# A change to a kernel

A Trainium2 kernel in Tile. Each change is traced through the code before it is run; then its result is given, and at the end why.

## The inputs

From the reference program:

~~~python
D_MODEL = 1024
BATCH = 1
SEQ = 1024
DEPTH = 1
NSA_HEADS = 8
NSA_KV_GROUPS = 2
NSA_HPG = NSA_HEADS // NSA_KV_GROUPS
NSA_HEAD_DIM = 64
N_NSA_BRANCH = 3
CMP_LEN = 32
CMP_STRIDE = 16
CMP_HIDDEN = 128
SLC_LEN = 64
SLC_TOPK = 16
WINDOW = 512
Q_BLOCK = 128
FORCE_SCORE = 1.0e4
GLA_HEADS = 4
GLA_DK = 64
GLA_DV = 128
GLA_GATE_RANK = 16
GLA_GATE_TAU = 16.0
GLA_CHUNK = 64
ROPE_THETA = 500000.0
ROPE_DIM = NSA_HEAD_DIM // 4
D_FF = (8 * D_MODEL + 3 * 256 - 1) // (3 * 256) * 256
EPS = 1e-6
NEG_INF = -1e30
NSA_Q_COLS = NSA_HEADS * NSA_HEAD_DIM
NSA_KV_COLS = N_NSA_BRANCH * 2 * NSA_KV_GROUPS * NSA_HEAD_DIM
NSA_GATE_COLS = NSA_HEADS * N_NSA_BRANCH
GLA_QK_COLS = GLA_HEADS * GLA_DK
GLA_V_COLS = GLA_HEADS * GLA_DV
MERGE_COLS = 2 * D_MODEL
IN_COLS = NSA_Q_COLS + NSA_KV_COLS + NSA_GATE_COLS + 2 * GLA_QK_COLS + 2 * GLA_V_COLS + GLA_GATE_RANK + MERGE_COLS
kernel_name = 'hybrid_nsa_gla_gated_merge_block'
_drawn_inputs = setup_inputs
def setup_inputs(seed: int = 0) -> dict:
    key = jax.random.key(seed)
    ks = jax.random.split(key, 20)
    L = DEPTH
    def nrm(k, shape, scale):
        return jax.random.normal(k, shape, jnp.float32) * scale
    flat_blk = CMP_LEN * NSA_HEAD_DIM
    return {
        'x': nrm(ks[0], (BATCH, SEQ, D_MODEL), 1.0),
        'norm_mix': 1.0 + nrm(ks[1], (L, D_MODEL), 0.02),
        'w_in': nrm(ks[2], (L, D_MODEL, IN_COLS), D_MODEL ** -0.5),
        'cmp_pe_k': nrm(ks[3], (L, CMP_LEN, NSA_HEAD_DIM), 0.1),
        'cmp_pe_v': nrm(ks[4], (L, CMP_LEN, NSA_HEAD_DIM), 0.1),
        'cmp_k_w1': nrm(ks[5], (L, flat_blk, CMP_HIDDEN), flat_blk ** -0.5),
        'cmp_k_w2': nrm(ks[6], (L, CMP_HIDDEN, NSA_HEAD_DIM), CMP_HIDDEN ** -0.5),
        'cmp_v_w1': nrm(ks[7], (L, flat_blk, CMP_HIDDEN), flat_blk ** -0.5),
        'cmp_v_w2': nrm(ks[8], (L, CMP_HIDDEN, NSA_HEAD_DIM), CMP_HIDDEN ** -0.5),
        'gla_gate_w2': nrm(ks[9], (L, GLA_GATE_RANK, GLA_QK_COLS), GLA_GATE_RANK ** -0.5),
        'gla_gate_b': nrm(ks[10], (L, GLA_QK_COLS), 0.1),
        'gla_norm': 1.0 + nrm(ks[11], (L, GLA_DV), 0.02),
        'w_up_nsa': nrm(ks[12], (L, NSA_Q_COLS, D_MODEL), NSA_Q_COLS ** -0.5),
        'w_up_gla': nrm(ks[13], (L, GLA_V_COLS, D_MODEL), GLA_V_COLS ** -0.5),
        'w_out': nrm(ks[14], (L, D_MODEL, D_MODEL), D_MODEL ** -0.5),
        'norm_ffn': 1.0 + nrm(ks[15], (L, D_MODEL), 0.02),
        'w_ffn_gate': nrm(ks[16], (L, D_MODEL, D_FF), D_MODEL ** -0.5),
        'w_ffn_up': nrm(ks[17], (L, D_MODEL, D_FF), D_MODEL ** -0.5),
        'w_ffn_down': nrm(ks[18], (L, D_FF, D_MODEL), D_FF ** -0.5),
        'norm_final': 1.0 + nrm(ks[19], (D_MODEL,), 0.02),
    }
def setup_inputs(seed=0):
    import zlib
    import numpy as np
    out = dict(_drawn_inputs(seed))
    spreads = {}
    factors = {'norm_mix': 3.578,
     'cmp_pe_k': 8.0,
     'cmp_pe_v': 20.92,
     'gla_gate_b': 3.536,
     'gla_norm': 7.603,
     'norm_ffn': 11.771,
     'norm_final': 8.021}
    for name, (base, spread) in spreads.items():
        noise = np.random.default_rng([zlib.crc32(name.encode()), seed]).standard_normal(out[name].shape)
        drawn = base * np.exp(spread * noise) if base else spread * noise
        out[name] = jnp.asarray(drawn.astype(out[name].dtype))
    for name, factor in factors.items():
        out[name] = (out[name] * factor).astype(out[name].dtype)
    return out
~~~

## The kernel

This version passes the check below. Parts that the changes do not touch are left out, as marked.

~~~python
from collections import deque
from contextlib import ExitStack
import numpy as np
import concourse.bass as bass
import concourse.tile as tile
from concourse import mybir
from concourse._compat import with_exitstack
F32 = mybir.dt.float32
F32R = mybir.dt.float32r
BF = mybir.dt.bfloat16
U8 = mybir.dt.uint8
AF = mybir.ActivationFunctionType
OP = mybir.AluOpType
AX = mybir.AxisListType.X
T, D, DFF = 1024, 1024, 2816
NK, NB, NF, NM = D // 128, T // 128, DFF // 128, D // 128
HD, HPG, NG, WIN = 64, 4, 2, 512
NCMP, CLEN, CSTRIDE = 63, 32, 16
GH, GDV = 4, 128
LEVELS = (64, 32, 16, 8, 4, 2, 1)
NLV = len(LEVELS)
EPS = 1e-6
NEG = -1e30
# ... lines 24 to 29 stand in the diff
NCONST = CMW + 320
def constants():
    c = np.zeros((128, NCONST), np.float32)
    r = np.arange(128)[:, None]
    j = np.arange(128)[None, :]
    c[:, CI:CI + 128] = r == j
# ... lines 36 to 44 left out
    late, edge = np.where(j <= r, 0.0, NEG), np.where(j > r, 0.0, NEG)
# ... lines 46 to 64 left out
class Fill:
    def __init__(self):
        self.q, self.credit = deque(), 0.0
    def add(self, items):
        self.q.extend(items)
    def run(self, ns):
        self.credit += ns
        while self.q and self.credit > 0:
            cost, fn = self.q.popleft()
# ... lines 74 to 77 left out
    def cost(self):
        return sum(c for c, _ in self.q)
    def flush(self):
        while self.q:
            self.q.popleft()[1]()
        self.credit = 0.0
# ... lines 84 to 89 left out
class Plan:
    def __init__(self, brs, fill, unit):
        self.fill, self.unit = fill, unit
# ... lines 93 to 98 left out
        self.prep = deque()
# ... lines 100 to 112 left out
        self.prep = deque((g, i, n - k) for g, i, k in self.prep)
# ... lines 114 to 116 left out
    def prepare(self):
        u = self.prep.popleft()[:2]
        self.unit(*u)
        t = self.on("D", self.t, 600.0)
        t = self.on("P", t, 2300.0)
        t = self.on("A", t + COPIED, 600.0)
        self.known[u] = self.on("P", t, 1300.0)
    def score_at(self):
        if not self.scores:
            return None
        b, fn, n = self.scores[0]
# ... lines 128 to 130 left out
        held = 0 if b.br == 0 else 1
# ... lines 132 to 134 left out
    def score(self):
        b, fn, n = self.scores.popleft()
        fn()
        w = 64 if b.br == 0 else 128 * b.nkb
        if b.br == 0:
            cost = 540.0
        else:
            cost = n * 2 * max(107.0, w / 2.4)
# ... lines 143 to 152 left out
        b.ready = max(b.ready or 0.0, t + LAT)
# ... lines 154 to 161 left out
    def turn(self):
        b, fn, n, last = self.turns.popleft()
# ... lines 164 to 173 left out
    def value_at(self):
        if not self.pend:
            return None
        t, _, _, b, _ = self.pend[0]
        return max(t, self.o) if b.br == 0 and b.j == 0 else t
    def value(self):
        _, later, n, b, last = self.pend.popleft()
# ... lines 181 to 205 left out
def layer_kernel(ctx, tc, a, outT):
    nc = tc.nc
    V, S, P, PE, SP = nc.vector, nc.scalar, nc.gpsimd, nc.tensor, nc.sync
    cst = ctx.enter_context(tc.tile_pool(name="cst", bufs=1))
    edge = ctx.enter_context(tc.tile_pool(name="edge", bufs=1, side="right"))
    edge.tile([128, 120], F32, name="edge")
    dr = ctx.enter_context(tc.tile_pool(name="dr", bufs=1, space=bass.MemoryType.DRAM))
    wpool = tc.alloc_tile_pool(name="wp", bufs=1)
# ... lines 214 to 218 left out
    def psum(nm, **tags):
        if "open" in banks:
            banks["open"].close()
        banks["open"] = ExitStack()
        banks["pool"] = banks["open"].enter_context(
            tc.tile_pool(name=nm, bufs=1, space=bass.MemoryType.PSUM, reuse_waits="tile"))
        banks["tags"] = tags
    def bank(tag, n=512):
        return banks["pool"].tile([128, n], F32, name=tag, bufs=banks["tags"][tag])
    ctx.callback(lambda: banks["open"].close())
    ctx.enter_context(tc.manual_schedule(engines={mybir.EngineType.PE}))
# ... lines 230 to 233 left out
    def ps_o():
        return bank("o")
    def ps_d():
        return bank("d")
    def ps_m():
        return bank("m")
    psum("pp1", m=2, t=3, o=2, d=1)
    def big(nm, dt=F32, shape=(1024,)):
        return sb.tile([128, *shape], dt, name=nm, tag="c", bufs=NBIG)
    def prob(nm, dt=F32, shape=(1024,)):
        return sb.tile([128, *shape], dt, name=nm, tag="p", bufs=4)
    def row(nm, dt=F32, shape=(1024,)):
        return rows.tile([128, *shape], dt, name=nm, tag="h", bufs=2 * NK)
    def mid(nm, dt=F32, shape=(512,)):
        return cur["pool"].tile([128, *shape], dt, name=nm, tag=cur["tag"], bufs=cur["bufs"])
    def small(nm, dt=F32, shape=(256,)):
        return sb.tile([128, *shape], dt, name=nm, tag="e", bufs=NSMALL)
    def tiny(nm, n, bufs=2):
        return sb.tile([128, n], F32, name=nm, bufs=bufs)
    def f(ap):
        return ap.bitcast(F32)
    def hs(hf):
        return slice(512 * hf, 512 * (hf + 1))
    def bs(b):
        return slice(128 * b, 128 * (b + 1))
# ... lines 259 to 262 left out
    onesr = cst.tile([128, 128], F32R, name="onesr")
# ... lines 264 to 267 left out
    gains = cst.tile([128, 3, NK], F32, name="gains")
# ... lines 269 to 284 left out
    def part(src, wh, wl, eng=None, wf=None, dma=SP.dma_start):
        n = src.shape[1]
        wf = (wpool.tile([128, 512], F32, name="wf", bufs=3) if wf is None else wf)[:, :n]
# ... lines 288 to 290 left out
    def raw_half(src, o, dma=SP.dma_start):
        n = min(4, src.shape[1] - o)
        wf = wpool.tile([128, 512], F32, name="wf", bufs=3)[:, :128 * n]
# ... lines 294 to 296 left out
        wh = wpool.tile([128, 4, 128], F32R, name="wh", bufs=3)
        wl = wpool.tile([128, 4, 128], F32R, name="wl", bufs=3)
# ... lines 299 to 302 left out
    def half_weights(src, o, dma=SP.dma_start):
        return half_parts(*raw_half(src, o, dma))
    def three(ps, wh, wl, xh, xl, first, last):
        PE.matmul(ps, wh, xh, start=first, stop=False)
        PE.matmul(ps, wh, xl, start=False, stop=False)
        PE.matmul(ps, wl, xh, start=False, stop=last)
    def dense(jobs, two=True, per=1, ready=None):
        w, out = dict(ready or {}), []
        todo = deque((n, o) for n, job in enumerate(jobs) for o in range(0, job[0].shape[1], 4) if (n, o) not in w)
        raw = deque()
# ... lines 313 to 316 left out
        def load():
            if not raw:
                fetch()
            if raw:
                at, t = raw.popleft()
                w[at] = half_parts(*t)
            fetch()
# ... lines 324 to 338 left out
    def products(getw, bank, xh, xl, w0, evac, fine=False):
# ... lines 340 to 360 left out
    def rms_root(st, n, denom, r, tmp=None):
        v, q = [t[:, :n] for t in tmp or (tiny("nv", 32), tiny("nq", 32))]
        S.activation(q, st[:, :n], AF.Ln, scale=1.0 / denom, bias=eps)
        V.tensor_scalar(v, st[:, :n], -0.5 / denom, -0.5 * EPS, op0=OP.mult, op1=OP.add)
        S.activation(q, q, AF.Exp, scale=-0.5)
        V.tensor_mul(v, v, q)
        V.tensor_mul(v, v, q)
        V.scalar_tensor_tensor(r, v, 1.5, q, op0=OP.add, op1=OP.mult)
# ... lines 369 to 389 left out
    def log_sigmoid(out, z, before=None):
# ... lines 391 to 393 left out
        S.activation(out, out, AF.Exp, scale=-1.0)
        S.activation(out, out, AF.Ln, bias=1.0)
        V.scalar_tensor_tensor(out, z, 0.0, out, op0=OP.min, op1=OP.subtract)
# ... lines 397 to 408 left out
    rbc = cst.tile([128, 1024], F32, name="rbc")
    rtok = mcst.tile([128, NB], F32, name="rtok")
    ssq = big("ssq")
    def load(dst, src, fn=None):
        tc.keep_in_program_order(fn() if fn else SP.dma_start(dst, src))
# ... lines 414 to 416 left out
        xf, wf = big("xf"), mid("ws")[:, :384]
        th, tl = row("hh", F32R), row("hl", F32R)
        wh, wl = wh2[:, k % 2, :384], wl2[:, k % 2, :384]
# ... lines 420 to 447 left out
    first = {(0, o): half_weights(a["w_t"][3], o, load) for o in (0, 4)}
# ... lines 449 to 452 left out
    def scaled(dst, ps, hf, s=None):
# ... lines 454 to 462 left out
        wh, wl = w0[k]
        for hf in range(2):
# ... lines 465 to 473 left out
    for hf in range(2):
# ... lines 475 to 487 left out
    def proj(evac, bank=ps_m, fine=False):
        def make(getw):
            out = []
            for hf in range(2):
                out += products(getw, bank, hhf[hf], hlf[hf], 0,
                                lambda p, hf=hf: evac(p, hf), fine)
            return out
        return make
    fill = Fill()
# ... lines 497 to 527 left out
            def fn():
                if g == 0:
                    d["ph"] = ps_m()
                dst = d["ph"][0:63, bs(g)]
                for j in range(16):
                    PE.matmul(dst, d["s"][g][:, 2 * j:2 * j + 993:16], d["w1"][j // 8][:, j % 8, :],
                              start=g + j == 0, stop=False)
                if g == 1:
                    for h in range(NG):
                        PE.matmul(d["ph"][0:63, bs(h)], ones[:, 0:63], d["b"], start=False, stop=h == NG - 1)
                    x, sg = d["h"], d["e"] = small("hx"), small("hs")
                    V.tensor_copy(x[0:63], d["ph"][0:63, :256])
                    log_sigmoid(sg[0:63], x[0:63])
                    S.activation(sg[0:63], sg[0:63], AF.Exp)
                    V.tensor_mul(x[0:63], x[0:63], sg[0:63])
# ... lines 543 to 595 left out
        def load(k):
            if k % per == 0:
                t["w"] = big("th", F32R), big("tl", F32R)
            o = (k % per) * ncol
            wh, wl = [w[:, o:o + ncol] for w in t["w"]]
            part(src[:, k, :], wh, wl, wf=mid("wt") if ncol > NA else None)
            parts.append((wh, wl))
        return [(0.0, lambda k=k: [load(k), load(k + 1)]) for k in range(0, NK, 2)], parts
    def token_proj(parts, ncol, evac, after={}):
# ... lines 605 to 614 left out
    j0, h0, t0, s0 = compress_job(0)
    j1, h1, t1, s1 = compress_job(1)
    lb, wb = token_weights(a["w_b"], 512, 2)
    work = dense([(a["w_t"][3], proj(lambda p, hf: scaled(kg[hf][:, 1, :], p, hf))), j0, key_job(0), j1, key_job(1)], ready=first)
# ... lines 619 to 628 left out
        src = ps[:, :256].rearrange("p (a d) -> p a d", a=4)
        S.activation(hi, src, AF.Copy, scale=rt)
        V.scalar_tensor_tensor(lo, src, rt, f(hi), op0=OP.mult, op1=OP.subtract)
# ... lines 632 to 634 left out
        S.activation(t, ps, AF.Copy, scale=rt)
# ... lines 636 to 643 left out
        ps = ps_t()
# ... lines 645 to 650 left out
        ps = ps_d()
# ... lines 652 to 670 left out
        ps = ps_o()
# ... lines 672 to 713 left out
        ps = ps_t()
        for j in range(2):
            PE.matmul(ps[:, 256 * j:256 * (j + 1)], d["k"][:, j, :], QZ[c % 2][:, :, j, :], start=True, stop=True)
        V.tensor_mul(d["at"].rearrange("p j o t -> p (j o) t"), ps.rearrange("p (m t) -> p m t", m=GH),
                     ident[:, None, :].to_broadcast([128, GH, 128]))
# ... lines 719 to 721 left out
        ps = ps_t()
# ... lines 723 to 744 left out
        ps = ps_o()
# ... lines 746 to 751 left out
        ps = ps_o()
# ... lines 753 to 760 left out
    after = {2: [lambda: turn_rank(0)], 3: [lambda: decay(0)], 4: [lambda: turn_rank(1)],
             5: [lambda: decay(1), lambda: gla_prep(0)]}
    token_proj(wa, NA, evac_a, after)
    gate = gz
    S.activation(gate, gz, AF.Exp, scale=-1.0)
    V.tensor_scalar(gate, gate, 1.0, None, op0=OP.add)
# ... lines 767 to 796 left out
    def gate_job(j, bank=ps_m, fine=False):
        def evac(p, hf):
            t = mid("zt")
            V.tensor_mul(t, p, rbc[:, hs(hf)])
            SP.dma_start(zd[j, :, hs(hf)], t)
# ... lines 802 to 807 left out
    for cost in gla_stream():
# ... lines 809 to 813 left out
        def evac(p, hf):
            t, e = TZ[h, hf][:, 1, :], mid("ze")
            V.tensor_mul(t, p, rbc[:, hs(hf)])
            log_sigmoid(e, t)
            S.activation(e, e, AF.Exp)
            P.tensor_tensor(t, t, e, OP.mult)
            gated_in.add((h, hf))
        return a["w_t"][12 + h], proj(evac)
    def squares(h, hf):
        tz, sq = prob("tz", shape=(2, 512)), mid("sq")
        TZ[h, hf] = tz
        SP.dma_start(tz[:, 0, :], obd[:, h, hs(hf)])
        qh, ql = mid("qh", F32R), mid("ql", F32R)
        S.activation(sq, tz[:, 0, :], AF.Square)
        S.activation(qh, sq, AF.Copy)
        P.tensor_tensor(ql, sq, f(qh), OP.subtract)
        return tz, qh, ql
    fill.add(dense([r_job(0), r_job(1), r_job(2), query_job(1, 0), r_job(3), query_job(1, 1)]))
    pieces = [(h, hf) for h in range(GH) for hf in range(2)]
    ahead = [squares(*pieces[0])]
    for n, (h, hf) in enumerate(pieces):
        if n + 1 < len(pieces):
            ahead.append(squares(*pieces[n + 1]))
        while (h, hf) not in gated_in:
# ... lines 838 to 840 left out
        ps = ps_t()
        for i, t in enumerate(parts):
            PE.matmul(ps, meanr, t, start=i == 0, stop=i == 1)
        nv, nq = mid("nv"), mid("nq")
        S.activation(nq, ps, AF.Ln, scale=-1.0, bias=eps)
        S.activation(nq, nq, AF.Exp, scale=-0.5)
        S.activation(nv, nq, AF.Square, scale=float(np.sqrt(0.5)))
        V.scalar_tensor_tensor(nv, ps, EPS, nv, op0=OP.subtract, op1=OP.mult)
        V.scalar_tensor_tensor(nq, nv, 1.5, nq, op0=OP.add, op1=OP.mult)
        t = tz[:, 0, :]
        V.scalar_tensor_tensor(t, t, ggain, nq, op0=OP.mult, op1=OP.mult)
# ... lines 852 to 895 left out
    class Branch:
        def __init__(self, g, i, j, br):
            self.g, self.i, self.j, self.br = g, i, j, br
            self.p = [None, None]
            if br == 0:
                self.nkb = 1
            else:
                self.k0 = 0 if br == 1 else max(0, i - 4)
                self.nkb = i + 1 - self.k0
# ... lines 905 to 928 left out
        def products(self, par, s, w, parts):
            d = UN[self.g, self.i]
            kk = ks[self.br - 1][self.g]
            for o, n in parts:
                dst = s[:, o:o + n]
                kv = kk[:, 128 * self.k0 + o:128 * self.k0 + o + n]
                PE.matmul(dst, d["qs"][par][:, 0, self.j, :], kv, start=True, stop=False)
                PE.matmul(dst, d["qs"][par][:, 1, self.j, :], kv, start=False, stop=True)
# ... lines 937 to 997 left out
        def turn(self, kb, n):
# ... lines 999 to 1003 left out
            def later():
                last = self.br == 2 and kb + n == self.nkb and self.j == 1
# ... lines 1006 to 1035 left out
    def up_job(m):
        def make(getw):
            def evac(p, hf):
                t = mid("zt")
                S.activation(t, p, AF.Copy)
                SP.dma_start(ud[m, :, hs(hf)], t)
            out = []
            for hf in range(2):
                out += products(getw, ps_fill, [t[:, hs(hf)] for t in obh], [t[:, hs(hf)] for t in obl], 0,
                                lambda p, hf=hf: evac(p, hf), True)
            return out
        return a["w_up"][m][:, 0:4, :], make
    early = {}
    fill.add([(0.0, lambda hf=hf: load_ob(hf, 0)) for hf in range(2)])
# ... lines 1050 to 1080 left out
    halves = deque((m, hf) for m in range(NM) for hf in range(2))
    def fetch():
        if halves:
            m, hf = halves.popleft()
            t = big("zz", shape=(2, 512))
            SP.dma_start(t, zd.rearrange("(a m) p t -> m p a t", a=2)[m][:, :, hs(hf)])
            if m in UP and hf == 0:
                US[m] = prob("u")
                SP.dma_start(US[m], ud[m])
            fetched[m, hf] = t, US.get(m)
    for _ in range(2):
# ... lines 1092 to 1106 stand in the diff
            for hf in range(2):
                def keep_ps(p, hf=hf):
                    ps[hf] = p
                def evac(p, hf=hf):
                    zz, u = fetched.pop((m, hf))
# ... lines 1112 to 1134 stand in the diff
    fa = tc.alloc_tile_pool(name="fa", bufs=1, reuse_waits="tile")
    cur.update(pool=fa, tag="t", bufs=23)
# ... lines 1137 to 1167 stand in the diff
    def two_parts(t):
        h, l = mid("sqh", F32R), mid("sql", F32R)
        tc.keep_in_program_order(S.activation(h, t, AF.Copy))
        tc.keep_in_program_order(P.tensor_tensor(l, t, f(h), OP.subtract))
        return h, l
    def total(st, parts, r):
        for i, t in enumerate(parts):
# ... lines 1175 to 1200 stand in the diff
                fn()
# ... lines 1202 to 1227 stand in the diff
                xh, xl = XB[x, k][:, 0, :], XB[x, k][:, 1, :]
                ps, c = self.ps[bank], slice(128 * k, 128 * k + 128)
                PE.matmul(ps, wh[:, c], xh, start=first and k == 0, stop=False, skip_group_check=not first)
                PE.matmul(ps, wh[:, c], xl, start=False, stop=False, skip_group_check=not first)
                PE.matmul(ps, wl[:, c], xh, start=False, stop=k == MH - 1, skip_group_check=not first)
        def copy(self, nm, bank):
            t = self.s[nm] = mid("sc")
            S.activation(t, self.ps[bank], AF.Copy)
# ... lines 1236 to 1246 stand in the diff
                self.done(self.p, "11", s.pop("1"), None)
            elif what == "copy3A":
                P.tensor_tensor(s["3"], s["3"], s.pop("5"), OP.add)
                self.done(self.p, "22", s.pop("3"), None)
            elif what == "12":
                V.tensor_add(s["2"], ps.pop("C"), s["2"])
                self.done(self.p, "12", s.pop("2"), None)
            elif what == "21":
                self.done(self.p, "21", None, ps.pop("A"))
# ... lines 1256 to 1280 stand in the diff
            t = g
        V.tensor_mul(t, g, t if ps is None else ps)
        U[blk] = t
        d, dma = actd[p], (S if p == NP - 1 else SP).dma_start
        if blk in ("11", "21", "22"):
            dma(d[dict([("11", 0), ("21", 1), ("22", 5)])[blk]], t)
        if "11" in U and "12" in U:
            t1 = U["T1"] = mid("t1")
            V.tensor_sub(t1, U["12"], U.pop("11"))
            dma(d[3], t1)
        if "22" in U and "T1" in U and "T2" not in U:
            t2 = U["T2"] = mid("t2")
            V.tensor_sub(t2, U["22"], U["T1"])
            dma(d[2], t2)
        if "22" in U and "12" in U:
            t3 = U.pop("12")
            P.tensor_tensor(t3, U.pop("22"), t3, OP.subtract)
            dma(d[4], t3)
        if "21" in U and "T2" in U:
            t4 = mid("t4")
            P.tensor_tensor(t4, U.pop("21"), U["T2"], OP.subtract)
            dma(d[6], t4)
            U.clear()
# ... lines 1304 to 1385 stand in the diff
    def first_sum(c):
        st = begun_sums[0, c.start] = ps_m()[:, :c.stop - c.start]
        PE.matmul(st, minus, sums[0][0][:, c], start=True, stop=False)
    minus = fa.tile([128, 128], F32, name="minus", tag="minus", bufs=1)
    V.tensor_scalar(minus, ones, -1.0, None, op0=OP.mult)
    sums = [[], []]
    H = [slice(0, 320), slice(320, 512)]
    def plus(blk, mp, ps, c=slice(0, 512)):
        xv = x1[blk, mp][:, c]
        V.tensor_add(xv, xv, ps[:, c])
    def square(blk, mp, n, add=True, c=slice(0, 512)):
        sq = mid("sq")
        S.activation(sq[:, c], x1[blk, mp][:, c], AF.Square)
        if add and sums[n]:
            V.tensor_add(sums[n][0], sums[n][0], sq)
        else:
            sums[n].append(sq)
    def store(blk, mp, hf, c=slice(0, 512), late=False):
        m = mp + (MH if blk[0] == "2" else 0)
        xv, at = x1[blk, mp][:, c], slice(512 * hf + c.start, 512 * hf + c.stop)
# ... lines 1406 to 1412 stand in the diff
            t = wd[nm, p] = room if (nm, p) == ("21", 0) else fb.tile([128, 512], F32, name="wd", tag="wd" + nm, bufs=NP)
            SP.dma_start(t, a["w_down"][p][int(nm[1]) - 1][int(nm[0]) - 1])
        return wd[nm, p]
# ... lines 1416 to 1430 stand in the diff
            return w12
        if n == 2:
            s2 = load_wd("11", p)
            V.tensor_sub(s2, wd["21", p], s2)
        if n == 4:
            s3 = wd.pop(("21", p))
            V.tensor_sub(wd["11", p], w12, wd["11", p])
# ... lines 1438 to 1441 left out
        V.tensor_sub(t, wd["22", p], wd["11", p])
    def both_halves(p, eng):
        wh, wl = split_w[p] = [fb.tile([128, 512], F32R, name="wd", tag="wd" + nm, bufs=NP) for nm in ("21", "11")]
        split(weight(6, p), wh, wl, eng)
    kept = {}
# ... lines 1447 to 1453 stand in the diff
        xh, xl = x[:, 0, :], x[:, 1, :]
        if h is None:
            wh = wpool.tile([128, 512], F32R, name="wh", bufs=3)
            wl = wpool.tile([128, 512], F32R, name="wl", bufs=3)
            split(weight(n, p), wh, wl, P)
        else:
            if p not in split_w:
                both_halves(p, P)
            wh, wl = split_w[p]
            kept[p] = xh, xl
        split(ar, xh, xl, V)
        return (wh, wl, xh, xl) if h is None else (wh, wl, xh[:, H[0]], xl[:, H[0]])
# ... lines 1466 to 1479 left out
        v, q = [fa.tile([128, 512], F32, name="nv", tag="ws", bufs=4)[:, :w] for _ in range(2)]
        S.activation(q, st, AF.Ln, scale=-1.0 / D, bias=eps)
        S.activation(q, q, AF.Exp, scale=-0.5)
        S.activation(v, q, AF.Square, scale=float(np.sqrt(0.5 / D)))
        V.scalar_tensor_tensor(v, st, D * EPS, v, op0=OP.subtract, op1=OP.mult)
        V.scalar_tensor_tensor(rbc[:, 512 * n + c.start:512 * n + c.stop], v, 1.5, q, op0=OP.add, op1=OP.mult)
    ALL = 4
    BANK = "ABABABA"
    OUT = ("11", "11", "12", "22", "22", "12", "21")
    todo = [(n, p) for n in range(7) for p in range(NP if n < 6 else ALL)]
    todo += [(6, p, h) for h in range(2) for p in range(ALL, NP)]
    ready, ps = deque(), {}
    at = {}
# ... lines 1493 to 1495 left out
        for mp in range(MH):
# ... lines 1497 to 1502 left out
    def finish_half(i, h):
        for mp in range(MH):
# ... lines 1505 to 1508 left out
        for k in range(2 * MH):
            late = h == 0 and k > MH
            when(i + (NP - ALL + 2 if late else 5 + k // 2), store, "12"[k // MH] + "1", k % MH, 0, H[h], late)
    with tc.manual_schedule(engines={mybir.EngineType.SP}):
# ... lines 1513 to 1518 left out
        for i, (n, p, *h) in enumerate(todo):
# ... lines 1520 to 1531 left out
            wh, wl, xh, xl = ready.popleft()
# ... lines 1533 to 1540 left out
            first = n in (0, 1, 3)
# ... lines 1542 to 1588 left out
    o["w_out"] = ktile(g["w_out"][0])
# ... lines 1590 to 1608 left out
~~~

## The check

Each version is built for the chip and then run in the instruction-level simulator with its race detector on. The run must end, and the outputs must be finite and agree with the reference within bounds. A version can fail by a data race, a semaphore race, a deadlock, NaN or inf, wrong values, a read of memory that it has not written, or a refusal by the build. The simulator fills memory that was never written with NaN and refuses most reads of bytes that still belong to an earlier tile. Tile gives a tile its slot at its first write; tiles of one tag take their slots in the order in which the code first writes them, while other ready work may be reordered; a deadlock over slots is found when the kernel is built. The race detector takes semaphore waits and drains, with what follows from them, as order. Queue order serves between TensorE's matmuls and transposes, except in the row-tile case below; on another engine it does not order a compute instruction's write after an earlier compute instruction's read, whatever the distance. It also counts as data races, when nothing orders them, two engines on one PSUM bank and 32-partition quadrant, reads included; two matmuls from different row tiles of one tiling mode into one bank and quadrant; and two Pool instructions in which different Q7 cores both read or both write the same 16 partitions, the cores being counted from each operand's start partition. A wait on an engine's compute instruction covers its earlier compute instructions. Most reads of SBUF or PSUM bytes last written under another tensor's name are refused, padding included.

## Change 1, to the kernel above

~~~diff
--- before.py
+++ after.py
@@ -24,6 +24,7 @@
 ROPE_THETA, ROPE_DIM = 500000.0, 16
 NP, MH = NF // 2, NM // 2
 NA = 296
+NWR = 14
 CI, CTRI, CCMP, CMUL, CLEV = 0, 128, 256, 768, 832
 CMS = CLEV + 64 * NLV
 CMW = CMS + 512
@@ -1092,15 +1093,19 @@
         fetch()
     fill.flush()
     fetch()
-    psum("pp3", m=7, o=1)
-    mg = [[None] * NK for _ in range(2)]
+    psum("pp3", m=8)
+    mg, raw = {}, {}
     merged = []
-    def let_merged(m):
+    def let_merged():
         if merged:
-            za, hf = merged.pop()
-            t = mg[hf][m] = row("mg", F32R, (2, 512))
-            tc.keep_in_program_order(S.activation(t[:, 0, :], za, AF.Copy))
-            V.tensor_tensor(t[:, 1, :], za, f(t[:, 0, :]), OP.subtract)
+            m, hf = merged.pop()
+            r = raw[m]
+            if hf == 0:
+                t = mg[m] = row("mg", F32R, (2, 512))
+                tc.keep_in_program_order(S.activation(t[:, 0, :], r[:, 0, :], AF.Copy))
+                V.tensor_tensor(t[:, 1, :], r[:, 0, :], f(t[:, 0, :]), OP.subtract)
+            elif m < MH:
+                V.tensor_sub(r[:, 0, :], r[:, 1, :], r[:, 0, :])
     def merge_job(m):
         def make(getw):
             out, ps = [], {}
@@ -1112,23 +1117,38 @@
                     za, zb = zz[:, 0, :], zz[:, 1, :]
                     fetch()
                     tc.keep_in_program_order(S.activation(zz, zz, AF.Sigmoid))
-                    let_merged(m - (hf == 0))
+                    let_merged()
+                    if hf == 0:
+                        raw[m] = row("mr", shape=(2, 512))
                     if m in UP:
                         P.tensor_tensor(zb, u[:, hs(hf)], zb, OP.mult)
                     else:
                         V.tensor_mul(zb, ps[hf], zb)
                     V.tensor_mul(za, za, p)
-                    V.tensor_add(za, za, zb)
-                    merged.append((za, hf))
+                    V.tensor_add(raw[m][:, hf, :], za, zb)
+                    merged.append((m, hf))
                     if m == NM - 1 and hf:
                         log_exp()
-                        let_merged(m)
                 if m not in UP:
                     out += products(getw, ps_m, [t[:, hs(hf)] for t in obh], [t[:, hs(hf)] for t in obl], 0, keep_ps)
                 out += products(getw, ps_m, [t[:, hs(hf)] for t in oah], [t[:, hs(hf)] for t in oal], 0 if m in UP else 4, evac)
             return out
         return a["w_up"][m][:, 4 if m in UP else 0:, :], make
-    fill.add(dense([merge_job(m) for m in range(NM)], ready=early))
+    first_w, first_wf = {}, {}
+    def fetch_first(i):
+        first_wf[i] = wpool.tile([128, 512], F32, name="wf", bufs=3)
+        SP.dma_start(first_wf[i], a["w_out"][i][:, 0:4, :].rearrange("p a b -> p (a b)"))
+    def prep_first(i):
+        wh = wpool.tile([128, 512], F32R, name="wh", bufs=3)
+        wl = wpool.tile([128, 512], F32R, name="wl", bufs=3)
+        wf = first_wf.pop(i)
+        S.activation(wh, wf, AF.Copy)
+        P.tensor_tensor(wl, wf, f(wh), OP.subtract)
+        first_w[i] = wh, wl
+    work = dense([merge_job(m) for m in range(NM)], ready=early)
+    for n, fn, i in ((-12, fetch_first, 0), (-11, fetch_first, 1), (-8, prep_first, 0), (-6, prep_first, 1), (-5, fetch_first, 2)):
+        work.insert(len(work) + n, (0.0, lambda fn=fn, i=i: fn(i)))
+    fill.add(work)
     fill.flush()
     sb.release()
     mcst.release()
@@ -1137,31 +1157,9 @@
     x1d = [[dr.tile([128, 512], F32, name="x1d") for _ in range(NM)] for _ in range(2)]
     sacc = [None, None]
     XN = {}
-    last = []
-    def let_last():
-        while last:
-            last.pop(0)()
-    def out_job(hf, m):
-        def make(getw):
-            def evac(p):
-                xv = XN[hf, m] = mid("xn")
-                sq = mid("sacc")
-                SP.dma_start(xv, a["xT"][:, m, hs(hf)])
-                V.tensor_add(xv, p, xv)
-                def squares():
-                    tc.keep_in_program_order(S.activation(sq, xv, AF.Square))
-                    S.dma_start(x1d[hf][m], xv)
-                    if m == 0:
-                        sacc[hf] = sq
-                    else:
-                        V.tensor_add(sacc[hf], sacc[hf], sq)
-                last.append(squares)
-                if m == NM - 1:
-                    let_last()
-            out = products(getw, ps_m, [t[:, 0, :] for t in mg[hf]], [t[:, 1, :] for t in mg[hf]], 0, evac)
-            out[5:5] = [(0.0, let_last)]
-            return out
-        return a["w_out"][m], make
+    def load_x(m, hf):
+        t = XN[m, hf] = mid("xn")
+        SP.dma_start(t, a["xT"][:, m, hs(hf)])
     def split(src, th, tl, eng):
         S.activation(th, src, AF.Copy)
         eng.tensor_tensor(tl, src, f(th), OP.subtract)
@@ -1175,26 +1173,15 @@
             PE.matmul(st, onesr, t, start=i == 0, stop=i == 1)
         rms_root(st, 512, float(D), r, [mid("nv"), mid("nq")])
     XB = {}
-    def normed(hf, m):
-        t = XN[hf, m]
-        V.scalar_tensor_tensor(t, t, gains[:, 1, m:m + 1], rbc[:, hs(hf)], op0=OP.mult, op1=OP.mult)
-        return t
-    def first_block(m):
-        t = XN[0, m]
-        tc.keep_in_program_order(
-            V.scalar_tensor_tensor(t, t, gains[:, 1, m:m + 1], rbc[:, hs(0)], op0=OP.mult, op1=OP.mult))
-        b = XB["11" if m < MH else "21", m % MH] = fa.tile([128, 2, 512], F32R, name="xb", tag="xb", bufs=8)
-        tc.keep_in_program_order(S.activation(b[:, 0, :], t, AF.Copy))
-        tc.keep_in_program_order(V.tensor_tensor(b[:, 1, :], t, f(b[:, 0, :]), OP.subtract))
     class Pair:
         def __init__(self, src, p, done):
             self.src, self.p, self.done = src, p, done
-            self.w, self.ps, self.s, self.kept = {}, {}, {}, {}
+            self.w, self.ps, self.s = {}, {}, {}
         def loads(self):
             self.raw = {}
             def one(i, o):
-                t = self.raw[f"{i + 1}{o + 1}"] = fa.tile([128, 512], F32, name="wr", tag="wr", bufs=8)
-                return SP.dma_start(t, self.src[2 * self.p + i][:, 4 * o:4 * o + 4, :].rearrange("p a b -> p (a b)"))
+                t = self.raw[f"{i + 1}{o + 1}"] = fa.tile([128, 512], F32, name="wr", tag="wr", bufs=NWR)
+                SP.dma_start(t, self.src[2 * self.p + i][:, 4 - 4 * o:8 - 4 * o, :].rearrange("p a b -> p (a b)"))
             return [lambda i=i, o=o: one(i, o) for i in range(2) for o in range(2)]
         def load(self):
             for fn in self.loads():
@@ -1202,26 +1189,19 @@
         def sums(self, nm):
             r = self.raw
             if nm not in r:
-                x, y = dict(S1=("21", "22"), S2=("S1", "11"), S3=("11", "21"), S4=("12", "S2"))[nm]
+                x, y = dict(S1=("21", "22"), S2=("S1", "11"), S3=("21", "11"), S4=("12", "S2"))[nm]
                 x, y = self.sums(x), self.sums(y)
                 t = r[nm] = fa.tile([128, 512], F32, name="ws", tag="ws", bufs=4)
                 V.tensor_tensor(t, x, y, OP.add if nm == "S1" else OP.subtract)
             return r[nm]
-        def early(self, nm):
-            t = fa.tile([128, 2, 512], F32R, name="w8", tag="xT3", bufs=MH)
-            tc.keep_in_program_order(S.activation(t[:, 0, :], self.raw[nm], AF.Copy))
-            tc.keep_in_program_order(P.tensor_tensor(t[:, 1, :], self.raw[nm], f(t[:, 0, :]), OP.subtract))
-            self.kept[nm] = t[:, 0, :], t[:, 1, :]
         def prep(self, step, eng=P):
-            if self.kept:
-                return
             t = self.sums(step[0])
             wh = wpool.tile([128, 512], F32R, name="wh", bufs=3)
             wl = wpool.tile([128, 512], F32R, name="wl", bufs=3)
             split(t, wh, wl, eng)
             self.w = dict(self.w, **{step[0]: (wh, wl)})
         def product(self, nm, x, bank, first, after):
-            wh, wl = self.kept[nm] if self.kept else self.w.pop(nm)
+            wh, wl = self.w.pop(nm)
             if first:
                 self.ps[bank] = ps_m()
             for k in range(MH):
@@ -1236,11 +1216,9 @@
             let_go()
         def after(self, what):
             s, ps = self.s, self.ps
-            if self.kept or what == "21":
+            if what == "21":
                 let_go()
-            if what.startswith("="):
-                self.done(self.p, what[1:], None, ps.pop(what[1:]))
-            elif what.startswith("copy"):
+            if what.startswith("copy"):
                 self.copy(what[4], what[5])
             if what == "11":
                 V.tensor_add(s["1"], ps.pop("B"), s["1"])
@@ -1256,25 +1234,32 @@
     SEVEN = (("11", "11", "A", True, "copy1A"), ("12", "21", "B", True, "11"), ("S2", "T2", "A", False, "copy2A"),
              ("S1", "T1", "C", True, "copy5C"), ("S3", "T3", "A", False, "copy3A"), ("S4", "22", "C", False, "12"),
              ("22", "T4", "A", False, "21"))
-    EIGHT = (("11", "11", "11", True, ""), ("12", "21", "11", False, "=11"), ("21", "11", "21", True, ""),
-             ("22", "21", "21", False, "=21"), ("11", "12", "12", True, ""), ("21", "12", "22", True, ""),
-             ("12", "22", "12", False, "=12"), ("22", "22", "22", False, "=22"))
     actd = [[dr.tile([128, 512], F32, name="actd") for _ in range(7)] for _ in range(NP)]
     G, U = {}, {}
+    def columns(blk):
+        return rbc[:, hs(int(blk[1]) - 1)]
+    waiting = None
     def gated(p, blk, t, ps):
+        if waiting is not None:
+            waiting.append((gated, p, blk, t, ps))
+            return
         if t is None:
             t = mid("g")
+            V.tensor_mul(t, ps, columns(blk))
+        else:
+            V.tensor_mul(t, t, columns(blk))
         G[p, blk] = t
-        if ps is None:
-            held.append(t)
-        else:
-            S.activation(t, ps, AF.Silu)
-    held = []
+        held.append((t, columns(blk)))
+    held = deque()
     def let_go():
         while held:
-            t = held.pop()
+            t, c = held.popleft()
             tc.keep_in_program_order(S.activation(t, t, AF.Silu))
+            tc.keep_in_program_order(P.tensor_tensor(t, t, c, OP.mult))
     def raised(p, blk, t, ps):
+        if waiting is not None:
+            waiting.append((raised, p, blk, t, ps))
+            return
         let_go()
         g = G.pop((p, blk))
         if t is None:
@@ -1304,82 +1289,225 @@
     pairs = []
     for p in range(NP):
         pairs += [Pair(a["w_gate"], p, gated), Pair(a["w_upf"], p, raised)]
-    todo = [(q, s) for n in (0, 4) for q in pairs[:2] for s in EIGHT[n:n + 4]]
-    todo += [(pairs[2], s) for s in EIGHT] + [(q, s) for q in pairs[3:] for s in SEVEN]
+    EARLY = 3
+    todo = [(q, s) for q in pairs[:EARLY] for s in SEVEN[:2]]
+    todo += [(q, s) for q in pairs[:EARLY] for s in SEVEN[2:]] + [(q, s) for q in pairs[EARLY:] for s in SEVEN]
     loads = deque(pairs)
-    def first_loads():
-        out = []
-        for _ in range(2):
-            out += loads.popleft().loads()
-        return out
-    def placed(work, at):
-        for i, cost, fn in sorted(at, key=lambda x: -x[0]):
-            work.insert(i, (cost, fn))
-        return work
-    fill.add(placed(dense([out_job(0, m) for m in range(NM)], False),
-                    [(15 + 6 * n, 0.0, lambda fn=fn: load(None, None, fn)) for n, fn in enumerate(first_loads())] + [(37 + 11 * n, 0.0, lambda nm=nm: pairs[0].early(nm)) for n, nm in enumerate(("11", "12", "21", "22"))]))
-    fill.flush()
-    work = dense([out_job(1, m) for m in range(NM)], False)
-    half_sums = {}
-    fill.add(placed(work, [(11, 0.0, lambda: half_sums.update({0: two_parts(sacc[0])})),
-                           (15, 450.0, lambda: total(ps_o(), half_sums[0], rbc[:, hs(0)]))]
-                    + [(26 + 6 * m, 0.0, lambda m=m: first_block(m)) for m in range(NM)]))
-    fill.flush()
+    class Out:
+        N = (("11", "11", "A"), ("12", "21", "B"), ("S2", "T2", "A"), ("S1", "T1", "B"), ("S3", "T3", "A"),
+             ("S4", "22", "B"), ("22", "T4", "A"))
+        TO = ("11", "11", "12", "22", "22", "12", "21")
+        def __init__(self):
+            self.raw, self.w, self.x, self.ps = {}, {}, {}, {}
+            for k in range(MH):
+                self.x["11", k], self.x["21", k] = mg[k], mg[MH + k]
+                self.raw_x(k)
+        def raw_x(self, k):
+            self.x["T1", k, "r"], self.x["T3", k, "r"] = raw[k][:, 0, :], raw[k][:, 1, :]
+            self.x["T4", k, "r"], self.x["22", k, "r"] = raw[MH + k][:, 0, :], raw[MH + k][:, 1, :]
+        def load(self, nm, m):
+            t = self.raw[nm, m] = fa.tile([128, 512], F32, name="wr", tag="wr", bufs=NWR)
+            i, o = int(nm[0]) - 1, int(nm[1]) - 1
+            SP.dma_start(t, a["w_out"][MH * i + m][:, 4 * o:4 * o + 4, :].rearrange("p a b -> p (a b)"))
+        def sums(self, m, late):
+            r = self.raw
+            if late == 0:
+                t = r["S1", m] = r.pop(("22", m))
+                V.tensor_add(t, t, r["21", m])
+                t = r["S2", m] = fa.tile([128, 512], F32, name="ws", tag="ws", bufs=4)
+                V.tensor_sub(t, r["S1", m], r["11", m])
+            elif late == 1:
+                t = r["S3", m] = r.pop(("21", m))
+                V.tensor_sub(t, r.pop(("11", m)), t)
+            else:
+                t = r["S4", m] = r.pop(("12", m))
+                V.tensor_sub(t, t, r.pop(("S2", m)))
+        def prep(self, i):
+            nm, m = self.N[i // MH][0], i % MH
+            if i in first_w:
+                self.w[i] = first_w.pop(i)
+                return
+            wh = wpool.tile([128, 512], F32R, name="wh", bufs=3)
+            wl = wpool.tile([128, 512], F32R, name="wl", bufs=3)
+            split(first_wf.pop(i) if i in first_wf else self.raw[nm, m] if i < 3 * MH else self.raw.pop((nm, m)), wh, wl, P)
+            self.w[i] = wh, wl
+        def product(self, i):
+            n, m = divmod(i, MH)
+            _, nm, bank = self.N[n]
+            first = n in (0, 1, 3)
+            if first:
+                self.ps[bank, m] = ps_m()
+            ps = self.ps[bank, m]
+            wh, wl = self.w.pop(i)
+            for k in range(MH):
+                x, c = self.x[nm, k], bs(k)
+                PE.matmul(ps, wh[:, c], x[:, 0, :], start=first and k == 0, stop=False, skip_group_check=not first)
+                PE.matmul(ps, wh[:, c], x[:, 1, :], start=False, stop=False, skip_group_check=not first)
+                PE.matmul(ps, wl[:, c], x[:, 0, :], start=False, stop=k == MH - 1, skip_group_check=not first)
+        def plus(self, i):
+            n, m = divmod(i, MH)
+            to = self.TO[n]
+            t = XN[m + (MH if to[0] == "2" else 0), int(to[1]) - 1]
+            V.tensor_add(t, t, self.ps[self.N[n][2], m])
+        def sub_t2(self, k):
+            t = self.x["T2", k, "r"] = mid("t2")
+            V.tensor_sub(t, self.x["22", k, "r"], self.x["T1", k, "r"])
+        def sub_t3(self, k):
+            V.tensor_sub(self.x["T3", k, "r"], self.x["22", k, "r"], self.x["T3", k, "r"])
+        def sub_t4(self, k):
+            V.tensor_sub(self.x["T4", k, "r"], self.x["T4", k, "r"], self.x["T2", k, "r"])
+        def block(self, nm, k, eng):
+            t = self.x[nm, k] = fa.tile([128, 2, 512], F32R, name="xo", **XTAG[nm])
+            split(self.x[nm, k, "r"], t[:, 0, :], t[:, 1, :], eng)
+    XTAG = dict(T2=dict(tag="xT3", bufs=MH), T1=dict(tag="xb", bufs=8), T3=dict(tag="xb", bufs=8),
+                **{"22": dict(tag="xT3", bufs=MH)}, T4=dict(tag="xb", bufs=8))
+    def kept_sum(m, hf):
+        t = XN[m, hf]
+        sq = mid("sacc")
+        S.dma_start(x1d[hf][m], t)
+        S.activation(sq, t, AF.Square)
+        SQ[m, hf] = sq
+    SQ = {}
+    def add_sum(m, hf):
+        sq = SQ.pop((m, hf))
+        if sacc[hf] is None:
+            sacc[hf] = sq
+        else:
+            V.tensor_add(sacc[hf], sacc[hf], sq)
+    def gained(m, hf):
+        t = XN[m, hf]
+        S.activation(t, t, AF.Copy, scale=gains[:, 1, m:m + 1])
+    FROM = {"11": (1, 1), "21": (0, 1), "22": (0, 0), "12": (1, 0)}
+    def raw_row(nm, k):
+        h, hf = FROM[nm]
+        return XN[MH * h + k, hf]
+    def ffn_block(nm, k, src, eng):
+        if nm in ("T1", "T3"):
+            b = fa.tile([128, 2, 512], F32R, name="xt", tag="xb", bufs=8)
+        elif nm == "T4":
+            b = fa.tile([128, 2, 512], F32R, name="xt", tag="xT3", bufs=MH)
+        else:
+            b = row("xt", F32R, (2, 512))
+        XB[nm, k] = b
+        split(raw_row(src, k), b[:, 0, :], b[:, 1, :], eng)
+    def ffn_sub(nm, k):
+        g = gains[:, 1, MH + k:MH + k + 1]
+        r11, r12, r21, r22 = [raw_row(n, k) for n in ("11", "12", "21", "22")]
+        if nm == "T1":
+            V.scalar_tensor_tensor(r11, r12, g, r11, op0=OP.mult, op1=OP.subtract)
+        elif nm == "T3":
+            V.scalar_tensor_tensor(r12, r12, g, r22, op0=OP.mult, op1=OP.subtract)
+        elif nm == "T2":
+            V.tensor_sub(r22, r22, r11)
+        else:
+            V.tensor_sub(r21, r21, r22)
+    half_sums, roots_at = {}, {}
+    def sum_parts(hf):
+        half_sums[hf] = two_parts(sacc[hf])
+    def sum_total(hf):
+        roots_at[hf] = ps_m()
+        for i, t in enumerate(half_sums.pop(hf)):
+            PE.matmul(roots_at[hf], onesr, t, start=i == 0, stop=i == 1)
+    def sum_root(hf):
+        rms_root(roots_at.pop(hf), 512, float(D), rbc[:, hs(1 - hf)], [mid("nv"), mid("nq")])
+    waiting = []
+    def let_in():
+        nonlocal waiting
+        late, waiting = waiting, None
+        for fn, *args in late:
+            fn(*args)
+    NOUT, JOBS = 7 * MH, {}
+    def do(i, fn, *args):
+        JOBS.setdefault(i, []).append((fn, args))
+    O = Out()
+    for k in range(MH):
+        for n in range(7):
+            do(MH * n + k + 1, O.plus, MH * n + k)
+        do(k // 2, O.sub_t2, k)
+        do(2 + k, O.sub_t3, k)
+        do(2 + k, O.block, "T2", k, P)
+        do((0, 2, 7, 8)[k], O.block, "T1", k, V)
+        do(8 + k, O.block, "T3", k, P)
+        do(13 + k, O.sub_t4, k)
+        do(13 + k, O.block, "22", k, V)
+        do(17 + k, O.block, "T4", k, P)
+        do((3, 4, 7, 8)[k], O.sums, k, 0)
+        do((5, 6, 9, 10)[k], O.sums, k, 1)
+        do((8, 9, 11, 12)[k], O.sums, k, 2)
+        for nm, at in (("22", 5), ("11", 17), ("21", 21)):
+            h, hf = FROM[nm]
+            m = MH * h + k
+            do(at + k + 1, kept_sum, m, hf)
+            do(at + k + 2, add_sum, m, hf)
+            do(at + k + 3, gained, m, hf)
+        do(12 + k, ffn_block, "22", k, "22", P)
+        do(21 + k, ffn_block, "11", k, "11", V)
+        do(25 + k, ffn_block, "21", k, "21", P)
+        do(26 + k, kept_sum, MH + k, 0)
+        do(26 + k, ffn_sub, "T1", k)
+        do(27 + k, add_sum, MH + k, 0)
+        do(28 + k, ffn_sub, "T3", k)
+        do(28 + k, ffn_sub, "T2", k)
+        do(29 + k, ffn_block, "T2", k, "22", P)
+        do(31 + k, ffn_block, "T1", k, "11", V)
+        do(32 + k, ffn_block, "T3", k, "12", P)
+        do(32 + k, ffn_sub, "T4", k)
+        do(34 + k, ffn_block, "T4", k, "21", V)
+    do(27, sum_parts, 1)
+    do(29, sum_total, 1)
+    do(30, sum_root, 1)
+    do(31, sum_parts, 0)
+    do(32, sum_total, 0)
+    do(33, sum_root, 0)
+    do(34, let_in)
+    for m in range(MH):
+        do(-1, load_x, m, 0)
+    LD = [("11", m) for m in range(3, MH)] + [("12", m) for m in range(MH)] + [("11", m) for m in range(3)]
+    LD += [(nm, m) for m in range(MH) for nm in ("21", "22")]
+    for n, x in enumerate(LD):
+        do(-1 if n < 5 else (n - 5) // 2, O.load, *x)
+    for m in range(MH):
+        do(4 + m, load_x, m, 1)
+        do(8 + m, load_x, MH + m, 1)
+        do(12 + m, load_x, MH + m, 0)
+        do(16 + m, O.load, "22", m)
+    parts_of = [(q, i, o) for q in pairs[:EARLY] for i, o in ((0, 0), (0, 1))]
+    first = [q.loads() for q in pairs[:EARLY]]
+    for n, fn in enumerate([first[q][j] for j0 in (0, 2) for q in range(EARLY) for j in (j0, j0 + 1)]):
+        do(20 + n, fn)
+    for _ in range(EARLY):
+        loads.popleft()
+    def prepare(i):
+        if i < NOUT:
+            O.prep(i)
+        elif i < NOUT + len(todo):
+            q, s = todo[i - NOUT]
+            if s is SEVEN[0] and i > NOUT + 2 * EARLY and loads:
+                loads.popleft().load()
+            q.prep(s, P)
+    def jobs(i):
+        for fn, args in JOBS.pop(i, ()):
+            fn(*args)
+    order = ExitStack()
+    order.enter_context(tc.manual_schedule(engines={mybir.EngineType.DVE, mybir.EngineType.Activation, mybir.EngineType.Pool}))
+    jobs(-1)
+    for i in range(2):
+        prepare(i)
+    for i in range(NOUT + len(todo)):
+        if i == NOUT + 7 * EARLY:
+            order.close()
+        if i == NOUT - 2 + 2 * EARLY:
+            loads.popleft().load()
+        if i < NOUT:
+            O.product(i)
+        else:
+            q, s = todo[i - NOUT]
+            q.product(*s)
+        prepare(i + 2)
+        if NOUT <= i < NOUT + len(todo) - 1:
+            q.after(s[4])
+        jobs(i)
     rows.release()
-    fr = tc.alloc_tile_pool(name="fr", bufs=1, side="right", reuse_waits="tile")
-    def block(nm, j, t, eng, tag=None):
-        b = XB[nm, j] = (fa if nm == "T3" else fr).tile([128, 2, 512], F32R, name="xt", tag="x" + (tag or nm), bufs=MH)
-        split(t, b[:, 0, :], b[:, 1, :], eng)
-    def second_block(m):
-        block(("12", "22")[m // MH], m % MH, XN[1, m], V, "T4" if m < MH else None)
-    def t2_block(j):
-        b11, b12, b22 = XN[0, j], XN[1, j], XN[1, MH + j]
-        V.tensor_sub(b11, b12, b11)
-        V.tensor_sub(b12, b22, b12)
-        V.tensor_sub(b22, b22, b11)
-        block("T2", j, b22, V)
-    def t1_block(j):
-        block("T1", j, XN[0, j], V)
-        V.tensor_sub(XN[0, MH + j], XN[0, MH + j], XN[1, MH + j])
-    def t3_block(j):
-        block("T3", j, XN[1, j], V)
-    def t4_block(j):
-        block("T4", j, XN[0, MH + j], V)
-    MAKE = [[] for _ in range(26)]
-    for n in range(NM):
-        MAKE[1 + 3 * n // 4] += [(lambda n: normed(1, n), n)] + [(second_block, n - 1)] * (n > 0)
-    MAKE[7].append((second_block, NM - 1))
-    for j in range(MH):
-        for i, fn, n in ((8 + 2 * j, t2_block, j),
-                         (16 + j, t1_block, j), (20 + j // 2, t3_block, j), (22 + j, t4_block, j)):
-            MAKE[i].append((fn, n))
-    def prepare(i):
-        if i < len(todo):
-            q, s = todo[i]
-            if s is SEVEN[0] and loads or i in (12, 18):
-                loads.popleft().load()
-            q.prep(s, V if 3 <= i < 26 else P)
-    ahead = deque(i for i in range(len(todo)) if not todo[i][0].kept)
-    for _ in range(3):
-        prepare(ahead.popleft())
-    order = ExitStack()
-    for i, (q, s) in enumerate(todo):
-        if i == 0:
-            order.enter_context(tc.manual_schedule(engines={mybir.EngineType.DVE}))
-        if i == 26:
-            order.close()
-        q.product(*s)
-        if not q.kept and ahead:
-            prepare(ahead.popleft())
-        if i == 0:
-            half_sums[1] = two_parts(sacc[1])
-        if i == 1:
-            total(ps_o(), half_sums[1], rbc[:, hs(1)])
-        if i < len(todo) - 1:
-            q.after(s[4])
-        for fn, j in MAKE[i] if i < len(MAKE) else ():
-            fn(j)
-    fr.release()
     fb = tc.alloc_tile_pool(name="fb", bufs=1, side="right", reuse_waits="tile")
     x1, wd, split_w = {}, {}, {}
     begun_sums = {}
@@ -1406,7 +1534,7 @@
         ins = V.scalar_tensor_tensor(xv, xv, gains[:, 2, m:m + 1], rbc[:, at], op0=OP.mult, op1=OP.mult)
         if late:
             tc.keep_in_program_order(ins)
-        (S if c.start and mp % 2 else SP).dma_start(outT[:, m, at], xv)
+        (S if c.start and mp % 2 else SP).dma_start(outT[:, m, 512 - 1024 * hf + at.start:512 - 1024 * hf + at.stop], xv)
     room = fb.tile([128, 512], F32, name="wd", tag="wd21", bufs=NP)
     def load_wd(nm, p):
         if (nm, p) not in wd:
@@ -1416,15 +1544,15 @@
     def load_x1(blk, mp):
         t = x1[blk, mp] = mid("x1")
         m, hf = mp + (MH if blk[0] == "2" else 0), int(blk[1]) - 1
-        SP.dma_start(t, x1d[hf][m])
+        SP.dma_start(t, x1d[1 - hf][m])
     def weight(n, p):
         if n == 0 and p < 3:
-            t = fa.tile([128, 512], F32, name="wr", tag="wr", bufs=8)
+            t = fa.tile([128, 512], F32, name="wr", tag="wr", bufs=NWR)
             SP.dma_start(t, a["w_down"][p][0][0])
             return t
         w = {nm: load_wd(nm, p) for nm in (("11",), ("21", "22"))[n]} if n < 2 else {}
         if n in (1, 4):
-            w12 = fa.tile([128, 512], F32, name="wr", tag="wr", bufs=8)
+            w12 = fa.tile([128, 512], F32, name="wr", tag="wr", bufs=NWR)
             SP.dma_start(w12, a["w_down"][p][1][0])
         if n == 1:
             V.tensor_add(w["21"], w["21"], w["22"])
@@ -1447,7 +1575,7 @@
     def operands(n, p, h=None):
         if h == 1:
             return *split_w[p], *[t[:, H[1]] for t in kept[p]]
-        ar = fa.tile([128, 512], F32, name="ar", tag="wr", bufs=8)
+        ar = fa.tile([128, 512], F32, name="ar", tag="wr", bufs=NWR)
         SP.dma_start(ar, actd[p][n])
         nm, tag, bufs = ("xk", "xT3", MH) if h == 0 and p < ALL + MH else ("xb", "xb", 8)
         x = fa.tile([128, 2, 512], F32R, name=nm, tag=tag, bufs=bufs)
~~~

### Trace

1. Hunks in diff order.
- `NWR = 14`: depth of tag "wr" (was 8).
- `psum("pp3", m=8)`: eight "m" banks, no "o".
- `let_merged`/`merge_job`: `mr` and `mg` rows (tag "h", 16 slots, 4 KiB each).
- `first_w`/`fetch_first`/`prep_first`: wpool tags wf, wh, wl, spliced into the work list.
- `out_job`, `first_block`, `normed`, EIGHT and pool `fr` go.
- `Pair`: contraction halves swapped, S3 sign flipped.
- `gated`/`let_go`: scale by `rbc` after the product; `waiting` defers.
- `Out`: seven-product form of w_out; tags wr, ws, xb, xT3, t.
- `JOBS` and the main loop: DVE, Activation and Pool in manual order.
- Tail: token halves swapped in `store` and `load_x1`; "wr" depth.

2. Merge. The evac for (m,0) writes `raw[m][:,0]` and appends (m,0). The evac for (m,1) pops it, writes `mg[m]` from `r[:, 0, :]`, then appends (m,1). The next evac pops that and, for m < 4, stores `r[1]-r[0]` in `r[0]`, after mg was taken. At m=7 the entry (7,1) is never popped. Is something lost? No: hf=1 with m ≥ MH does nothing, and (7,0) was popped by (7,1). Rows: 8 mr + 8 mg = 16 slots.

3. Algebra of `Out`. T1 = x12−x11, T2 = x22−T1, T3 = x22−x12, T4 = x21−T2. S1 = w21+w22, S2 = S1−w11, S3 = w11−w21, S4 = w12−S2. Bank A runs P1, +S2T2, +S3T3, +w22T4; bank B runs P2, then afresh S1T1, +S4x22. `TO` adds A and B to 11, A after n=2 to 12, B after n=3 and A after n=4 to 22, B after n=5 to 12, and A after n=6 to 21. Each is the right Winograd sum.

4. Weights. `prep(0)` and `prep(1)` take `first_w`, `prep(2)` takes `first_wf[2]`, `prep(3)` reads raw ("11",3), loaded at −1. For k=0, S1/S2 form at 3, S3 at 5, S4 at 8; S2 is prepared at 6. For k=3, S1/S2 at 8, S2 prepared at 9, S3 at 10, S4 at 12. Matrix 12 is prepared at 2 to 5, before S4 overwrites it. "22" is reloaded at 16+m and prepared at 22+m. No key is popped early.

5. Sixteen "wr" loads against 14 slots: do the last two (21_3, 22_3) starve? Their reader is sums(3,0) at 8. 11_0 ends with sums(0,1) at 5 and 11_1 with sums(1,1) at 6, neither needing 21_3, so two slots come free from the pool in time. The three early pairs take 12 from 20 on, when S4 and 22 are draining. Two of the fourth pair's four loads wait on pairs whose products do not need them.

6. Operand blocks. xb (8): T1 at 0,2,7,8 and T3 at 8..11 fill it; T4 at 17..20 follows T1's last product, 15. FFN T1 and T3 at 31..35 follow products 19 and 27. xT3 (4): T2 is used through 11, "22" is written 13..16 and used through 23, FFN T4 is written at 34..37. Products need T2 by 8, T1 by 12, T3 by 16, 22 by 20, T4 by 24; all are written earlier. Rows for FFN 22, 11, 21 (12..28) reuse mg (free after 7) and mr (the last T4 source is split at 20).

7. FFN inputs. "11" is (1,1), "12" (1,0), "21" (0,1), "22" (0,0), so both feature and token halves swap. The weight slice `4 - 4 * o:8 - 4 * o`, `hs(1 - hf)`, `x1d[1 - hf]` and the `store` offset swap to match. r12 is never scaled by the gain, but T1 and T3 multiply it by `g`. T3 comes out negated, and S3 = 21−11 cancels that. For k=3, the block of "21" is written at 28 and read by product 29; T2 at 32 for 34; T1 at 34 for 35; T3 at 35 for 36; T4 at 37 for 38.

8. Overwrites. `kept_sum` sends `t` to x1d and squares it before `gained` scales it in place, two iterations later; both accesses are tracked on the tile, so Tile supplies the waits. `ffn_sub` T1 at 26+k overwrites r11 after its split at 21+k. T3 at 28+k overwrites r12 after `kept_sum` at 26+k.

9. Norm. hf=1 sums end at 26, parts at 27, total at 29, root at 30; hf=0 sums end at 30, parts at 31, total at 32, root at 33; `let_in` at 34. Products 28..33 only append to `waiting`. `nonlocal waiting` rebinds the same name, so later calls run directly. silu(g·r) times r times raw up is the right scaling.

10. Slots of "t" (23), since three engines are now in fixed order. At 12: 13 xn + 4 t2 + 1 sum = 18. At 27: 16 xn + 2 sums + 1 square + sqh + sql = 21. At 28: the second sum has gone and one sc has come, 21. At 30: 16 xn + 1 sum + 2 sc + nv + nq = 21. At 31: 21, then xn drains. No allocation waits on something later in its own engine's order.

11. PSUM. Four A and four B fill the eight banks; n=3 takes B banks freed by `plus` at 5..8. At 28 the B banks are free; three kept A banks, a B and a total fit. Whether a left-out line still calls `ps_o()` under pp3 cannot be seen; the removed `total(ps_o(), …)` calls are the printed ones.

12. wpool: `prep_first` holds two of three wh slots. A later dense load of two halves would wedge; the load positions in `dense` are left out. The inserts lie within the last dozen entries, where lookahead would normally have loaded everything.

13. Space in the tail, bytes per partition. printed fa: t 47104, xb 32768, xT3 16384, wr 28672, ws 8192, minus 512 = 133632. fb: three wd tags × 11 × 2048 = 67584. wpool 18432, edge 480, printed cst 4704. Sum 224832, of 229376 physical. The Trainium skill puts the usable part near 208 KiB (212992) after the descriptor scratch. The earlier sum was 212544 plus unprinted constants, so the old total does not settle whether the scratch is reserved here; no printed DMA is issued from GpSimd. This remains the open risk.

14. Weighing. Algebra, lifetimes, slots and banks close on printed lines. The riskiest new access is `gained` rewriting XN in place beside the x1d store, closed by the tile tracking of step 8. The main threats are a space refusal (step 13) and, less, a wh deadlock (step 12). The job positions fit every lifetime followed, so a pass is forecast, with the build's space check as the likeliest failure.

Verdict before the run: it passes the check (chance of passing: 64 in 100).

### Result

The version passed the check.

## Why change 1 passed

A near version deadlocked:

~~~text
DeadlockException: Deadlock detected!
Tile wr_9344 (needed by I-9345, InstDMACopy from kernel.py::1311) is waiting for a slot of tag 'wr' (without tag= or offset=, a tile's tag is its name) of pool 'fa' (bufs=14); all of that tag's slots are held by wr_9195, wr_9197, wr_9199, wr_9201, wr_9203, wr_9229, wr_9231, wr_9255, wr_9257, wr_9284, wr_9286, wr_9313, wr_9315, wr_9342.
If the tiles on a line above must be live at the same time, raise bufs= for their tag or give some of them another tag.
  line 1730, in kernel: with tile.TileContext(nc, schedule_with_timeline_sim=True) as tc:
~~~

From that version to this one:

~~~diff
--- before.py
+++ after.py
@@ -1312,12 +1312,13 @@
         def sums(self, m, late):
             r = self.raw
-            if not late:
+            if late == 0:
                 t = r["S1", m] = r.pop(("22", m))
                 V.tensor_add(t, t, r["21", m])
                 t = r["S2", m] = fa.tile([128, 512], F32, name="ws", tag="ws", bufs=4)
                 V.tensor_sub(t, r["S1", m], r["11", m])
-            else:
+            elif late == 1:
                 t = r["S3", m] = r.pop(("21", m))
                 V.tensor_sub(t, r.pop(("11", m)), t)
+            else:
                 t = r["S4", m] = r.pop(("12", m))
                 V.tensor_sub(t, t, r.pop(("S2", m)))
@@ -1431,6 +1432,7 @@
         do(13 + k, O.block, "22", k, V)
         do(17 + k, O.block, "T4", k, P)
-        do(3 + k, O.sums, k, False)
-        do(9 + k, O.sums, k, True)
+        do((3, 4, 7, 8)[k], O.sums, k, 0)
+        do((5, 6, 9, 10)[k], O.sums, k, 1)
+        do((8, 9, 11, 12)[k], O.sums, k, 2)
         for nm, at in (("22", 5), ("11", 17), ("21", 21)):
             h, hf = FROM[nm]
~~~

The tightest place is tag "wr": `LD` issues sixteen w_out loads into `NWR = 14` slots, and the last two are ("21", 3) and ("22", 3). Their first reader is `sums` for k=3. DVE, Activation and Pool run in the written order under `manual_schedule`, so here two slots must be freed by work written before that call.

The line that does this is `do((5, 6, 9, 10)[k], O.sums, k, 1)`. Its `r.pop(("11", m))` makes the S3 subtraction the last read of ("11", 0) at job 5 and of ("11", 1) at job 6. The k=3 call of `do((3, 4, 7, 8)[k], O.sums, k, 0)` comes at 8. ("11", 0) to ("11", 2) have no `prep` reader, because those products use `first_w` and `first_wf`.

In the near version `do(3 + k, O.sums, k, False)` put the k=3 sum at 6, while the first call that frees a slot was `do(9 + k, O.sums, k, True)` at 9. S1 stays in the slot of "22" until its split at 10. So DVE waits at 6 for a load whose slot can be freed only by work ordered behind that wait: DVE's own call at 9, or the split at 10, which follows the split of S2 for k=3 in Activation's and Pool's order. The message names fourteen held slots and a waiting DMA; that it is ("21", 3), the fifteenth load, is likely but not named.

The rule comes from the message (bufs=14, all held) and the code's order. The near version gave no program to run on a chip.

The trace in hindsight. The forecast was right, and step 5 decided it: it found the sixteen loads against fourteen slots and closed it with `sums(0,1) at 5` and `sums(1,1) at 6` ahead of job 8. Recounted: 16 loads, 14 slots; the 21 "t" slots of step 10 at 27 and 30; 224832 bytes in step 13.

The pass settles the open doubts: the build accepted the space (step 13), so 212992 bytes was not the limit it applied; the `wh` slots did not wedge (step 12, which rested on left-out lines of `dense`); and no left-out line made the run fail over the missing "o" tag (step 11).

To carry over. When a change puts an engine in manual order and gives a tag fewer slots than the loads issued before its first reuse, check that the last reads freeing the missing slots are not ordered behind the first instruction on that engine that needs the late loads: on that engine they are written before it, and on another engine they do not follow work that waits for it.
